# Layer-0 attention: low-part splits of the first output-weight units and the per-group output split moved from GpSimd to the Vector engine

A Trainium2 kernel in raw Bass, reviewed for correctness before it was run.

## The reference

~~~python
import jax, jax.numpy as jnp
from jax import lax
import numpy as np
D_MODEL = 1024
BATCH = 1
SEQ = 512
DEPTH = 2
GRID_W = 64
CTX_LEN = 256
N_EVEN = (DEPTH + 1) // 2
N_ODD = DEPTH // 2
HEAD_DIM = 64
BLK = 128
POOL_WINDOWS = (2, 4, 8, 16)
POOL_GROUPS = 4
POOL_CH = D_MODEL // 2
POOL_GC = POOL_CH // POOL_GROUPS
B_HEADS = (D_MODEL // 2) // HEAD_DIM
B_KV = B_HEADS // 4
WINDOW = 128
AB_IN = POOL_CH + (B_HEADS + 2 * B_KV) * HEAD_DIM
C_HEADS = D_MODEL // HEAD_DIM
C_KV = C_HEADS // 4
C_IN = (C_HEADS + 2 * C_KV) * HEAD_DIM
D_FF = (8 * D_MODEL // 3) // 128 * 128
ROPE_BASE = 10000.0
EPS = 1e-6
NEG = -1e30
kernel_name = "hybrid_pool_window_global_convffn_dit"
def rms_norm(x, g):
    xf = x.astype(jnp.float32)
    y = xf * lax.rsqrt(jnp.mean(xf * xf, axis=-1, keepdims=True) + EPS)
    return (y * g.astype(jnp.float32)).astype(x.dtype)
def rope_tables(T):
    rows = T // GRID_W
    row = jnp.repeat(jnp.arange(rows), GRID_W).astype(jnp.float32)
    col = jnp.tile(jnp.arange(GRID_W), rows).astype(jnp.float32)
    n_freq = HEAD_DIM // 4
    freqs = ROPE_BASE ** (-jnp.arange(n_freq, dtype=jnp.float32) / n_freq)
    ang = jnp.concatenate([row[:, None] * freqs, col[:, None] * freqs], axis=-1)
    return jnp.cos(ang), jnp.sin(ang)
def apply_rope(x, cos, sin):
    half = HEAD_DIM // 2
    T = x.shape[1]
    shp = (1, T) + (1,) * (x.ndim - 3) + (half,)
    c, s = cos.reshape(shp), sin.reshape(shp)
    xf = x.astype(jnp.float32)
    x1, x2 = xf[..., :half], xf[..., half:]
    return jnp.concatenate([x1 * c - x2 * s, x2 * c + x1 * s], axis=-1).astype(x.dtype)
def attend(q, k, v, mask=None, sink=None):
    s = jnp.einsum('bqhgd,bkhd->bhgqk', q, k).astype(jnp.float32) * (HEAD_DIM ** -0.5)
    if mask is not None:
        s = jnp.where(mask, s, NEG)
    m = jnp.max(s, axis=-1, keepdims=True)
    if sink is not None:
        sk = sink.astype(jnp.float32)[None, :, :, None, None]
        m = jnp.maximum(m, sk)
    e = jnp.exp(s - m)
    den = jnp.sum(e, axis=-1, keepdims=True)
    if sink is not None:
        den = den + jnp.exp(sk - m)
    p = (e / den).astype(v.dtype)
    return jnp.einsum('bhgqk,bkhd->bqhgd', p, v)
def windowed_latent_attention(q, k, v, kc, vc, sink):
    B, T = q.shape[:2]
    nb = T // BLK
    pad = ((0, 0), (BLK, BLK), (0, 0), (0, 0))
    kp, vp = jnp.pad(k, pad), jnp.pad(v, pad)
    qi = jnp.arange(BLK)[:, None]
    ki = jnp.arange(3 * BLK)[None, :]
    ctx_ok = jnp.ones((BLK, kc.shape[1]), dtype=bool)
    def block(n):
        start = n * BLK
        qb = lax.dynamic_slice_in_dim(q, start, BLK, axis=1)
        kb = jnp.concatenate([lax.dynamic_slice_in_dim(kp, start, 3 * BLK, axis=1), kc], axis=1)
        vb = jnp.concatenate([lax.dynamic_slice_in_dim(vp, start, 3 * BLK, axis=1), vc], axis=1)
        qpos = start + qi
        kpos = start - BLK + ki
        band = (jnp.abs(qpos - kpos) <= WINDOW) & (kpos >= 0) & (kpos < T)
        mask = jnp.concatenate([band, ctx_ok], axis=1)
        return attend(qb, kb, vb, mask, sink)
    out = lax.map(block, jnp.arange(nb))
    return jnp.moveaxis(out, 0, 1).reshape(B, T, -1)
def global_latent_attention(q, k_all, v_all):
    B, T = q.shape[:2]
    nb = T // BLK
    def block(n):
        qb = lax.dynamic_slice_in_dim(q, n * BLK, BLK, axis=1)
        return attend(qb, k_all, v_all)
    out = lax.map(block, jnp.arange(nb))
    return jnp.moveaxis(out, 0, 1).reshape(B, T, -1)
def pool_mix(u, w, scale):
    B, T = u.shape[:2]
    uf = u.astype(jnp.float32)
    cs = jnp.concatenate([jnp.zeros_like(uf[:, :1]), jnp.cumsum(uf, axis=1)], axis=1)
    t = jnp.arange(T)
    means = []
    for g, win in enumerate(POOL_WINDOWS):
        lo = jnp.clip(t - win // 2, 0, T)
        hi = jnp.clip(t + win // 2, 0, T)
        cnt = (hi - lo).astype(jnp.float32)[None, :, None]
        means.append((cs[:, hi, g] - cs[:, lo, g]) / cnt)
    pooled = jnp.stack(means, axis=2)
    d = (pooled - uf).astype(u.dtype)
    y = jnp.einsum('btgc,gce->btge', d, w).reshape(B, T, POOL_CH)
    return y * scale
def split_ab(p):
    B, T = p.shape[:2]
    o = POOL_CH
    u = p[..., :o].reshape(B, T, POOL_GROUPS, POOL_GC)
    q = p[..., o:o + B_HEADS * HEAD_DIM].reshape(B, T, B_KV, B_HEADS // B_KV, HEAD_DIM)
    o += B_HEADS * HEAD_DIM
    k = p[..., o:o + B_KV * HEAD_DIM].reshape(B, T, B_KV, HEAD_DIM)
    o += B_KV * HEAD_DIM
    v = p[..., o:o + B_KV * HEAD_DIM].reshape(B, T, B_KV, HEAD_DIM)
    return u, q, k, v
def mixer_ab(h, hc, w_in, w_out, pool_w, pool_scale, sink, cos, sin, need_ctx):
    u, q, k, v = split_ab(h @ w_in)
    uc, qc, kc, vc = split_ab(hc @ w_in)
    q, k = apply_rope(q, cos, sin), apply_rope(k, cos, sin)
    a = windowed_latent_attention(q, k, v, kc, vc, sink)
    y = jnp.concatenate([pool_mix(u, pool_w, pool_scale), a], axis=-1) @ w_out
    yc = None
    if need_ctx:
        B, L = hc.shape[:2]
        ac = attend(qc, kc, vc, None, sink).reshape(B, L, -1)
        yc = jnp.concatenate([pool_mix(uc, pool_w, pool_scale), ac], axis=-1) @ w_out
    return y, yc
def split_c(p, q_g, k_g):
    B, T = p.shape[:2]
    o = C_HEADS * HEAD_DIM
    q = p[..., :o].reshape(B, T, C_KV, C_HEADS // C_KV, HEAD_DIM)
    k = p[..., o:o + C_KV * HEAD_DIM].reshape(B, T, C_KV, HEAD_DIM)
    o += C_KV * HEAD_DIM
    v = p[..., o:o + C_KV * HEAD_DIM].reshape(B, T, C_KV, HEAD_DIM)
    return rms_norm(q, q_g), rms_norm(k, k_g), v
def mixer_c(h, hc, w_qkv, w_out, q_g, k_g, cos, sin, need_ctx):
    q, k, v = split_c(h @ w_qkv, q_g, k_g)
    qc, kc, vc = split_c(hc @ w_qkv, q_g, k_g)
    q, k = apply_rope(q, cos, sin), apply_rope(k, cos, sin)
    k_all = jnp.concatenate([k, kc], axis=1)
    v_all = jnp.concatenate([v, vc], axis=1)
    y = global_latent_attention(q, k_all, v_all) @ w_out
    yc = None
    if need_ctx:
        B, L = hc.shape[:2]
        yc = attend(qc, kc, vc).reshape(B, L, -1) @ w_out
    return y, yc
def conv_ffn(h, w_up, conv_w, conv_b, w_down):
    u = h @ w_up
    up = jnp.pad(u, ((0, 0), (1, 1), (0, 0)))
    u = up[:, :-2] * conv_w[0] + up[:, 1:-1] * conv_w[1] + up[:, 2:] * conv_w[2] + conv_b
    a, b = jnp.split(u, 2, axis=-1)
    return (jax.nn.gelu(a) * b) @ w_down
def ada_params(cvec, w, b):
    return jnp.split(jax.nn.silu(cvec) @ w + b, 6, axis=-1)
def pre_mod(x, g, shift, scale):
    return rms_norm(x, g) * (1 + scale) + shift
def post_add(x, y, g, gate):
    return x + gate * rms_norm(y, g)
def setup_inputs(seed: int = 0) -> dict:
    key = jax.random.key(seed)
    ks = jax.random.split(key, 24)
    f32 = jnp.float32
    D = D_MODEL
    def nrm(k, shape, s):
        return jax.random.normal(k, shape, f32) * s
    return {
        "x": nrm(ks[0], (BATCH, SEQ, D), 1.0),
        "c": nrm(ks[1], (BATCH, D), 1.0),
        "ctx": nrm(ks[2], (BATCH, CTX_LEN, D), 1.0),
        "c_ctx": nrm(ks[3], (D,), 1.0),
        "ada_w": nrm(ks[4], (DEPTH, D, 6 * D), 0.5 * D ** -0.5),
        "ada_b": nrm(ks[5], (DEPTH, 6 * D), 0.02),
        "mix_pre_g": 1.0 + nrm(ks[6], (DEPTH, D), 0.02),
        "mix_post_g": 1.0 + nrm(ks[7], (DEPTH, D), 0.02),
        "ffn_pre_g": 1.0 + nrm(ks[8], (DEPTH, D), 0.02),
        "ffn_post_g": 1.0 + nrm(ks[9], (DEPTH, D), 0.02),
        "ab_w_in": nrm(ks[10], (N_EVEN, D, AB_IN), D ** -0.5),
        "ab_w_out": nrm(ks[11], (N_EVEN, POOL_CH + B_HEADS * HEAD_DIM, D), D ** -0.5),
        "pool_w": nrm(ks[12], (N_EVEN, POOL_GROUPS, POOL_GC, POOL_GC), POOL_GC ** -0.5),
        "pool_scale": 1.0 + nrm(ks[13], (N_EVEN, POOL_CH), 0.1),
        "sink_logit": nrm(ks[14], (N_EVEN, B_KV, B_HEADS // B_KV), 0.5),
        "c_w_qkv": nrm(ks[15], (N_ODD, D, C_IN), D ** -0.5),
        "c_w_out": nrm(ks[16], (N_ODD, C_HEADS * HEAD_DIM, D), D ** -0.5),
        "c_q_g": 1.0 + nrm(ks[17], (N_ODD, HEAD_DIM), 0.02),
        "c_k_g": 1.0 + nrm(ks[18], (N_ODD, HEAD_DIM), 0.02),
        "ffn_w_up": nrm(ks[19], (DEPTH, D, 2 * D_FF), D ** -0.5),
        "ffn_conv_w": nrm(ks[20], (DEPTH, 3, 2 * D_FF), 3 ** -0.5),
        "ffn_conv_b": nrm(ks[21], (DEPTH, 2 * D_FF), 0.02),
        "ffn_w_down": nrm(ks[22], (DEPTH, D_FF, D), D_FF ** -0.5),
    }
def reference(x, c, ctx, c_ctx, ada_w, ada_b, mix_pre_g, mix_post_g, ffn_pre_g, ffn_post_g,
              ab_w_in, ab_w_out, pool_w, pool_scale, sink_logit,
              c_w_qkv, c_w_out, c_q_g, c_k_g,
              ffn_w_up, ffn_conv_w, ffn_conv_b, ffn_w_down):
    T = x.shape[1]
    cos, sin = rope_tables(T)
    xc = ctx
    for l in range(DEPTH):
        need_ctx = l < DEPTH - 1
        sh1, sc1, g1, sh2, sc2, g2 = [m[:, None, :] for m in ada_params(c, ada_w[l], ada_b[l])]
        csh1, csc1, cg1, csh2, csc2, cg2 = ada_params(c_ctx, ada_w[l], ada_b[l])
        h = pre_mod(x, mix_pre_g[l], sh1, sc1)
        hc = pre_mod(xc, mix_pre_g[l], csh1, csc1)
        i = l // 2
        if l % 2 == 0:
            y, yc = mixer_ab(h, hc, ab_w_in[i], ab_w_out[i], pool_w[i], pool_scale[i], sink_logit[i],
                             cos, sin, need_ctx)
        else:
            y, yc = mixer_c(h, hc, c_w_qkv[i], c_w_out[i], c_q_g[i], c_k_g[i], cos, sin, need_ctx)
        x = post_add(x, y, mix_post_g[l], g1)
        f = conv_ffn(pre_mod(x, ffn_pre_g[l], sh2, sc2), ffn_w_up[l], ffn_conv_w[l], ffn_conv_b[l], ffn_w_down[l])
        x = post_add(x, f, ffn_post_g[l], g2)
        if need_ctx:
            xc = post_add(xc, yc, mix_post_g[l], cg1)
            fc = conv_ffn(pre_mod(xc, ffn_pre_g[l], csh2, csc2), ffn_w_up[l], ffn_conv_w[l], ffn_conv_b[l], ffn_w_down[l])
            xc = post_add(xc, fc, ffn_post_g[l], cg2)
    return x
_drawn_inputs = setup_inputs
def setup_inputs(seed=0):
    import zlib
    import numpy as np
    out = dict(_drawn_inputs(seed))
    spreads = {}
    factors = {'mix_pre_g': 7.853,
     'mix_post_g': 6.608,
     'ffn_pre_g': 5.258,
     'ffn_post_g': 7.096,
     'sink_logit': 8.0,
     'c_q_g': 8.0,
     'c_k_g': 8.0,
     'ffn_conv_b': 5.403}
    for name, (base, spread) in spreads.items():
        noise = np.random.default_rng([zlib.crc32(name.encode()), seed]).standard_normal(out[name].shape)
        drawn = base * np.exp(spread * noise) if base else spread * noise
        out[name] = __import__('jax').numpy.asarray(drawn.astype(out[name].dtype))
    for name, factor in factors.items():
        out[name] = (out[name] * factor).astype(out[name].dtype)
    return out
~~~

## The kernel before

This version passed the check below.

Parts that the change does not touch are left out, as marked.

~~~python
from contextlib import ExitStack
import concourse.bass as bass
from concourse import mybir
F32 = mybir.dt.float32
F32R = mybir.dt.float32r
BF16 = mybir.dt.bfloat16
ALU = mybir.AluOpType
ACT = mybir.ActivationFunctionType
AX_X = mybir.AxisListType.X
P = 128
BANK = 512
D = 1024
KC = D // P
SEQ, CTX = 512, 256
LAT_T, CTX_T = SEQ // P, CTX // P
ALL_T = LAT_T + CTX_T
TOK = SEQ + CTX
HD = 64
GROUP = 4
POOL_CH = D // 2
POOL_WINDOWS = (2, 4, 8, 16)
PAD = max(POOL_WINDOWS) // 2
UBUF = SEQ + CTX + 4 * PAD
B_HEADS, B_KV = 8, 2
C_HEADS, C_KV = 16, 4
DFF = (8 * D // 3) // 128 * 128
FT = DFF // P
EPS = 1e-6
SCALE = HD ** -0.5
STREAMS = ((0, SEQ), (SEQ, CTX))
PADDED = ((PAD, SEQ), (SEQ + 3 * PAD, CTX))
RAW = 3
UNITS = {"proj0": 12, "out0": 8, "up0": 2 * FT, "down0": 2 * FT,
         "proj1": 12, "out1": 8, "up1": 2 * FT, "down1": FT}
RINGS = {"proj": 4, "out": 4, "up": 3, "down": 3}
FIRST_UNIT = {}
# ... lines 37 to 40 left out
VEC_ROWS = 52
ADA0_PAIRS = 2 * KC
ADA0_SLOTS = 5
C_AT = 6
CONV_ROWS = 3 * 2 * FT
BIAS_ROWS = 2 * 2 * FT
PROJ = {
# ... lines 48 to 59 left out
INTERLEAVE = ("S0 S1 F E0 D0 C S2 E1 C F D1 C E2 S3 D2 C C E3 D3 F C F".split(),
              "S0 S1 F F E0 D0 C C E1 S2 C D1 C E2 S3 D2 C C E3 D3 F".split())
OUT_DONE = (4, 3)
def fill_ada():
    at = {}
    for p in range(ADA0_PAIRS):
        at.setdefault(p + 7 if p >= 12 else 4 * (p // 3) + p % 3 + 4, []).append(("A", p, 0))
    slot = max(at) + 1
    at[slot] = [("P", 0, 0)]
    for n, (half, what) in enumerate((h, w) for w in "ZU" for h in range(2)):
        at[slot + 1 + 2 * n] = [(what, half, 0)]
        at[slot + 2 + 2 * n] = [(what.lower(), half, 0)]
    return at, slot + 9
def fill_steps(l):
    if l == 0:
        at, slot = fill_ada()
        at[0], at[1] = [("M", 2, 0), ("M", 3, 0)], [("m", 2, 0), ("m", 3, 0)]
        at.setdefault(7, []).append(("H", 0, 0))
        at.setdefault(11, []).append(("H", 1, 0))
        at[slot - 8].append(("H", 2, 0))
        at[slot - 6].append(("H", 3, 0))
        for n in range(OUT_DONE[0]):
            for u in range(4):
                at.setdefault(slot + 5 * n + u, []).append(("W", n, (2 * u, 2 * u + 1)))
            at.setdefault(slot + 5 * n + 4, []).append(("Y", n, 0))
        return at
    at = {3 * u + 2: [("H", u, 0)] for u in range(4)}
    for n in range(OUT_DONE[1]):
        first = 3 * (C_KV * n + 5) + 2
        for k in range(KC):
            at.setdefault(first + k, []).append(("W", n, (k,)))
        at.setdefault(first + KC + 1, []).append(("Y", n, 0))
    return at
BEHIND = 2
PT = BEHIND + 1
def attention_steps(groups, order, fill):
    steps, turned = [], []
    slots = order.count("C")
    filled = 0
    def product():
        g, i = turned.pop(0)
        steps.append(("V", g, i))
        if i == len(groups[g][2]) - 1:
            steps.append(("O", g, 0))
    for g in range(len(groups) + 1):
        n = len(groups[g - 1][2]) if g else 0
        at = {c * slots // n: c for c in range(n)}
        slot = 0
        for token in order:
            if token == "C":
                if slot in at:
                    steps.append(("T", g - 1, at[slot]))
                    turned.append((g - 1, at[slot]))
                    if len(turned) > BEHIND:
                        product()
                slot += 1
            elif token == "F":
                steps += fill.get(filled, [])
                filled += 1
            elif g < len(groups):
                steps.append((token[0], g, int(token[1])))
    assert filled > max(fill)
    while turned:
        product()
    return steps
SCORE_W = (5 * P, 6 * P)
def key_pieces(keys):
    out = []
    for i, t in enumerate(keys):
        if out and out[-1][1] + out[-1][2] == t * P and (i * P) % BANK:
            out[-1][2] += P
        else:
            out.append([i * P, t * P, P])
    return out
def hybrid_backbone_kernel(nc, x_in, c, ctx_in, c_ctx, ada_w, ada_b, mix_pre_g, mix_post_g, ffn_pre_g,
# ... lines 135 to 138 left out
    with es:
        cursor = [(nc.sbuf_base + 63) // 64 * 64]
        def sb(name, shape, dt=F32, at=None):
            size = 2 if dt == BF16 else 4
            for s in shape[1:]:
                size *= s
            size = (size + 63) // 64 * 64
            if at is None:
                at = cursor[0]
                cursor[0] += size
# ... lines 149 to 155 left out
        hT_lo = keep("hT_lo", [P, KC, TOK], F32R)
        raw = keep("raw", [P, RAW, 1024])
        split_at = cursor[0]
        w_hi = keep("w_hi", [P, 4, 1024], F32R)
# ... lines 160 to 245 left out
        ow_end, a = sb("ow_end", [P, 2, 1024], F32R, a)
        tops.append(a)
        ada0_at = region + 4 * (B_HEADS * TOK + 2 * B_KV * TOK + 2 * ALL_T * B_KV * HD)
        ada0_w = [sb(f"ada0_w{i}", [P, D], F32, ada0_at + i * KB4)[0] for i in range(ADA0_SLOTS)]
# ... lines 250 to 264 left out
        gelu, a = sb("gelu", [P, TOK], F32, a)
        tops.append(a)
        tail_g = [sb(f"tail_g{i}", [P, 3, TOK], F32R, region + 12 * TOK * i)[0] for i in range(2)]
        last_g = [sb(f"last_g{i}", [P, SEQ], F32R, region + 4 * TOK * i)[0] for i in range(2)]
        hT_at = split_at - RAW * 4096 - 2 * KC * TOK * 4
        y0d, b = sb("y0d", [P, ALL_T, BANK], F32, hT_at)
        sqjd, b = sb("sqjd", [P, 2, BANK], F32, b)
# ... lines 272 to 275 left out
        assert b <= hT_at + 2 * KC * TOK * 4
        assert hT_at + 2 * KC * TOK * 4 + RAW * 4096 == split_at
        assert max(tops) <= nc.sbuf_usable_end, (tops, nc.sbuf_usable_end)
        ps = es.enter_context(nc.psum_tensor("ps", [P, 8, BANK], F32))
# ... lines 280 to 282 left out
        def sem(name):
            return es.enter_context(nc.semaphore(name))
# ... lines 285 to 288 left out
        store_done = sem("store_done")
        landed = [sem(f"w_landed{i}") for i in range(RAW)]
        hi_split = sem("w_hi_split")
        lo_split = sem("w_lo_split")
        used = {k: sem(f"{k}_w_used") for k in UNITS if not k.startswith("out")}
        closed = {k: sem(f"{k}_closed") for k in ("pe", "act", "dve", "pool")}
        sems = {}
        def s(name):
            if name not in sems:
                sems[name] = sem(name)
            return sems[name]
# ... lines 300 to 321 left out
        def load_unit(sp, phase, m, src, width, turn=0, per_turn=0):
            n = FIRST_UNIT[phase] + m
            if n >= RAW:
                sp.wait_ge(lo_split, turn * per_turn + (n - RAW + 1))
            sp.dma_start(raw_view(n % RAW, src, width), src).then_inc(landed[n % RAW], 16)
        def raw_view(slot, src, width):
            v = raw[:, slot, 0:width]
            return v if len(src.shape) == 2 else v.rearrange("p (k n) -> p k n", k=src.shape[1])
        def four(ap):
            return ap.rearrange("p (a n) -> p a n", a=4)
        def out_w(l, part, u, k0=0, k1=2):
            if l == 1 and u < 2:
                gap = (hT_hi, hT_lo)[u]
                return gap[:, 4 * part + 2 * k0:4 * part + 2 * k1, SEQ:TOK]
            if l == 0:
                w = (ow_end[:, part, :], ow_gate[:, part, :], ow_ada[:, part, :], ow_ada[:, 2 + part, :])[u]
            else:
                w = (None, None, ow_x[:, part, :], ow_end[:, part, :])[u]
            return w[:, k0 * BANK:k1 * BANK].rearrange("p (a n) -> p a n", n=BANK // 2)
        def out_split_hi(act, l, u):
            n = FIRST_UNIT[f"out{l}"] + u
            act.wait_ge(landed[n % RAW], 16 * (n // RAW + 1))
            if l == 0 and u >= 2:
                act.wait_ge(s("ada0_mm"), ADA0_PAIRS)
            nc.scalar.activation(out_w(l, 0, u), four(raw[:, n % RAW, :]), ACT.Copy).then_inc(hi_split, 1)
        def out_split_lo(pool, l, u):
            n = FIRST_UNIT[f"out{l}"] + u
            pool.wait_ge(hi_split, n + 1)
            nc.gpsimd.tensor_tensor(out_w(l, 1, u), four(raw[:, n % RAW, :]), out_w(l, 0, u).bitcast(F32),
                                    ALU.subtract).then_inc(lo_split, 1)
        def out_half0(pe, l, t, k, acc):
            tt = slice(t * P, (t + 1) * P)
            u, kk = divmod(k, 2)
            outp = acc.rearrange("p (a n) -> p a n", a=2)
            return mm3(outp, hT_hi[:, k, tt], hT_lo[:, k, tt], out_w(l, 0, u, kk, kk + 1), out_w(l, 1, u, kk, kk + 1),
                       k == 0, k == KC - 1)
        def query_half(c):
            u, i = divmod(c, 2)
            return 2 * (u % 2) + i, BANK * (u < 2)
        def halves(phase, m):
            return phase == "proj0" and m >= 8
        def split_to(part, phase, m, width):
            if halves(phase, m):
                slot, c0 = query_half(2 * (m - 8))
                return part[:, slot:slot + 2, c0:c0 + BANK]
            c0 = BANK if phase == "down0" and m >= 2 * FT - 3 else 0
            return part[:, unit_slot(phase, m), c0:c0 + width]
        def split_from(phase, m, width):
            v = raw[:, (FIRST_UNIT[phase] + m) % RAW, 0:width]
            return v.rearrange("p (a n) -> p a n", a=2) if halves(phase, m) else v
        def split_hi(act, phase, m, width, turn=0, per_turn=0, free=True):
            n = FIRST_UNIT[phase] + m
            act.wait_ge(landed[n % RAW], turn * (16 * per_turn // RAW) + 16 * (n // RAW + 1))
            if halves(phase, m):
                act.wait_ge(used[phase], 2 * (m - 8) + 2)
            elif free:
                ring = RINGS[phase[:-1]]
                act.wait_ge(used[phase], turn * per_turn + (m - ring + 1))
            nc.scalar.activation(split_to(w_hi, phase, m, width), split_from(phase, m, width),
                                 ACT.Copy).then_inc(hi_split, 1)
        def split_lo(pool, phase, m, width, turn=0, per_turn=0, by=nc.gpsimd):
            n = FIRST_UNIT[phase] + m
            pool.wait_ge(hi_split, turn * per_turn + (n + 1))
            by.tensor_tensor(split_to(w_lo, phase, m, width), split_from(phase, m, width),
                             split_to(w_hi, phase, m, width).bitcast(F32), ALU.subtract).then_inc(lo_split, 1)
        def wait_split(pe, phase, m, turn=0, per_turn=0):
# ... lines 388 to 420 left out
        def setup_tensor(pe):
            pe.wait_ge(rows_landed, 16 * 6)
            for n, (t, r) in enumerate(((0, VEC_ROWS), (1, CONV_ROWS), (2, CONV_ROWS), (3, BIAS_ROWS))):
                if n == 1:
                    pe.wait_ge(s("conv_landed"), 16 * 4)
                nc.tensor.transpose(bank(n, r), vecs[0:r, t, :], ident[0:r, 0:r]).then_inc(s("rows_turned"), 1)
            close(pe, "pe")
        SETUP_DVE = 5
        SETUP_DONE = 12
        def setup_vector(dve):
# ... lines 431 to 438 left out
            dve.wait_ge(s("exp_c"), 1)
            nc.vector.tensor_scalar(silu[:, 1, :], silu[:, 0, :], 1.0, None, ALU.add).then_inc(s("setup_dve"), 1)
            dve.wait_ge(s("setup_dve"), 7)
            nc.vector.reciprocal(silu[:, 0, :], silu[:, 1, :]).then_inc(s("setup_dve"), 1)
# ... lines 443 to 457 left out
        ADA_RING = 4
        START_MACS = 8
        START_RING = 4
# ... lines 461 to 524 left out
        START_BANK, START_TURNED = 6, 7
# ... lines 526 to 607 left out
        def x_normed(dve, tag, t):
            dve.wait_ge(s("norm_rms"), norm_base(tag, "rms") + 2 * t + 2)
            nc.vector.tensor_scalar(xn[:, t, :], x[:, t, :], xrms[:, t:t + 1], None, ALU.mult).then_inc(s("norm_xn"), 1)
        NORM_RING = {"mix0": 2, "mix1": 3}
        def norm_chunk(tag, k):
# ... lines 613 to 633 left out
        def late_vector(dve):
# ... lines 635 to 639 left out
            nc.vector.tensor_copy(mask_b[:, :, :], mask_f[:, :, :]).then_inc(s("late_dve"), 1)
            nc.vector.tensor_scalar(nsink[:, :], nsink[:, :], -1.0, None, ALU.mult).then_inc(s("late_dve"), 1)
            nc.vector.tensor_copy(pw_hi[:, :, :], pw[:, :, :]).then_inc(s("late_dve"), 1)
            dve.wait_ge(s("late_dve"), 4)
# ... lines 644 to 717 left out
        U_BANK = (6, 4, 0, 2)
        U_FIRST = 2
        KV_FIRST = 2
        ACC_BANKS = ((0, 1), (6, 7, 4, 5, 0, 1))
        TURN_LAG = (2, 3)
# ... lines 723 to 941 left out
        QUERY_SPLITS = {1: 8, 2: 9, ALL_T - 1: 11}
        DIFFERENCE_AFTER = (0, 2, 6, 8)
        def window_sums(pool, windows):
            for f in windows:
                pool.wait_ge(s("u_read"), 2 * f + 2)
                src, reach = ubuf[:, f, :], 1
                for step in range(f + 1):
# ... lines 949 to 957 left out
                    elif f:
                        pool.wait_ge(s("pool_d32"), 3 * f)
                    nc.gpsimd.tensor_tensor(dst[:, lo:hi], a, b, ALU.add).then_inc(s("win_sum"), 1)
                    src = dst
                    reach += max(1, 2 ** step)
        def proj_pool(pool, l, before):
# ... lines 964 to 968 left out
            for gi, (kind, _, width, nt, _) in enumerate(PROJ[l]):
                if kind == "pool":
                    nc.gpsimd.memset(ubuf[:, :, :], 0.0).then_inc(s("u_zeroed"), 1)
                    for i in range(4):
                        split_lo(pool, phase, m, unit_width(l, m))
# ... lines 974 to 987 left out
        def proj_vector(dve, l, before):
# ... lines 989 to 993 left out
            if l:
                dve.wait_ge(s("gain_landed"), 2 * 16)
                nc.vector.tensor_scalar(qk_gain[:, 0, :], qk_gain[:, 0, :], SCALE, None, ALU.mult).then_inc(s("qk_tab"), 1)
                dve.wait_ge(s("qk_tab"), 1)
                for i in range(4):
# ... lines 999 to 1002 left out
            for n, (gi, kind, t, heads, h0) in enumerate(tiles):
                W = heads * HD
# ... lines 1005 to 1083 left out
        def pool_difference(dve, f):
            acc = sums[:, f % 2, :]
            dve.wait_ge(s("win_sum"), (f + 1) * (f + 2) // 2)
            for v, (p0, w) in enumerate(PADDED):
                e = acc[:, p0:p0 + w]
                ends = e.rearrange("p (a n) -> p a n", n=PAD)[:, 0:w // PAD:w // PAD - 1, :]
# ... lines 1090 to 1107 left out
        def attn_setup(l):
            groups = attention_groups(l)
            first = [0]
            for g in groups:
                first.append(first[-1] + len(g[2]))
            return groups, attention_steps(groups, INTERLEAVE[l], fill_steps(l)), first
        mx, negm, den, rden, esink = (small[:, i, :] for i in range(5))
        def scores(l, h, width):
# ... lines 1116 to 1118 left out
        O_BANK, FILL_BANK = 6, 7
        FIRST_HALF_BANKS = ((1, FILL_BANK), (FILL_BANK,))
# ... lines 1121 to 1172 left out
            kk = slice(4 * half, 4 * half + 4)
            for v in range(2):
                nc.vector.tensor_copy(add_col[:, 1, v, kk], turned[:, ada_row(0, 3, v), :])
                op = nc.vector.scalar_tensor_tensor(out=mul_col[:, 1, v, kk], in0=turned[:, ada_row(0, 4, v), :], scalar=1.0,
                                                    in1=cols[:, 16 + 4 * half:20 + 4 * half], op0=ALU.add, op1=ALU.mult)
            op.then_inc(s("ada0_columns"), 1)
            if half:
                rows = slice(ADA0_ROW, ADA0_ROW + ADA0_ROWS)
                nc.vector.tensor_tensor(gate_rows[rows, :], gate_rows[rows, :], ada0_post[rows, :],
                                        ALU.mult).then_inc(s("gates_made0"), 1)
        def attn_tensor(pe, l, last_turn):
            groups, steps, first = attn_setup(l)
            q_t = (q0T[:, :, :], qT[:, :].rearrange("p (h n) -> p h n", h=C_HEADS))[l]
            k_t = (k0T, kT)[l]
            v_hl = (v0, v1)[l]
            per = 2 if l == 0 else 1
            per_tile = len([g for g in groups if g[1] == 0])
            for kind, g, i in steps:
                if kind in "APZUWYHzuMm":
                    if kind == "M":
                        pool_product(pe, g)
                    elif kind == "A":
                        if g == 0:
                            pe.wait_ge(s("pool_out"), 16)
                        ada0_products(pe, g)
                    elif kind == "Z":
                        ada0_fold(pe, g)
                    elif kind == "U":
                        ada0_turn(pe, g)
                    elif kind == "W":
                        for k in i:
                            if g == 0 and k % 2 == 0:
                                wait_split(pe, f"out{l}", k // 2)
                            if k == 0 and g >= len(FIRST_HALF_BANKS[l]):
                                pe.wait_ge(s(f"mixpost{l}_ysq"), g - len(FIRST_HALF_BANKS[l]) + 1)
                            if k == 0 and g == 0 and l == 0:
                                pe.wait_ge(s("ada0_columns"), 2)
# ... lines 1210 to 1214 left out
                    continue
                j, n, keys, masks = groups[g]
                if kind == "S":
                    h = 4 * g + i
                    if h >= 2:
                        pe.wait_ge(s(f"exp_done{l}"), per * (h - 2) + 1)
                    elif h == 0:
                        pe.wait_ge(s(f"turned_read{l}"), rope_plan(l)[1][ALL_T + 1])
                    else:
# ... lines 1224 to 1228 left out
                    for part in range(2):
                        for p0, k0, w in pieces:
                            mm = nc.tensor.matmul(sc[:, p0:p0 + w], lhs, k_t[:, part, j, k0:k0 + w],
                                                  start=part == 0 and p0 % BANK == 0, stop=part == 1,
                                                  skip_group_check=True)
                    for c, t in enumerate(keys):
                        if t in masks:
                            mm = nc.tensor.matmul(sc[:, c * P:(c + 1) * P], ident_b[:, :], mask_b[:, masks[t], :],
                                                  start=False, stop=True, skip_group_check=True)
                    mm.then_inc(s(f"scores{l}"), 1)
                elif kind == "T":
                    cg = first[g] + i
                    pe.wait_ge(s(f"prob_norm{l}"), 4 * g + 4)
# ... lines 1242 to 1245 left out
                                                 probs(l)[:, g % 2, h, i * P:(i + 1) * P], ident[:, :])
                    mm.then_inc(s(f"prob_turned{l}"), 1)
                elif kind == "V":
                    cg = first[g] + i
                    pe.wait_ge(s(f"pT_lo{l}"), cg + 1)
                    if i == 0 and g:
                        pe.wait_ge(s(f"o_read{l}"), 2 * g)
                        pe.wait_ge(s(f"o_sum{l}"), 2 * g)
                    vt = v_hl[:, keys[i], j, :, :].rearrange("p a d -> p (a d)")
                    nc.tensor.matmul(bank(O_BANK), vt, pT_hi[:, cg % PT, :], start=i == 0, stop=False,
                                     skip_group_check=True)
                    mm = nc.tensor.matmul(bank(O_BANK), vt, pT_lo[:, cg % PT, :], start=False,
                                          stop=i == len(keys) - 1, skip_group_check=True)
                    mm.then_inc(s(f"pv{l}"), 1)
            close(pe, "pe")
        def attn_scalar(act, l):
            groups, steps, first = attn_setup(l)
            for kind, g, i in steps:
                if kind in "APZUWYHzuMm":
                    if kind == "m":
                        pool_hi(act, g)
                    elif kind == "H":
                        out_split_hi(act, l, g)
                    elif kind == "P":
                        act.wait_ge(s("ada0_mm"), ADA0_PAIRS)
                        nc.scalar.activation(ada0_part[:, :], bank(FILL_BANK), ACT.Copy).then_inc(s("ada0_part"), 1)
                    elif kind == "Y":
                        act.wait_ge(s(f"mixpost{l}_acc"), g + 1)
                        acc = first_half_acc(l, g)
                        first_half_scalar(act, f"mixpost{l}", four(acc), y0_tile(l, g))
                        act.wait_ge(s(f"mixpost{l}_y0"), g + 1)
                        nc.scalar.activation(acc, acc, ACT.Square,
                                             accum_out=ssum[:, 0, g:g + 1]).then_inc(s(f"mixpost{l}_ysq"), 1)
                    continue
                j, n, keys, masks = groups[g]
                h = 4 * g + i
                if kind == "E":
                    act.wait_ge(s(f"smax{l}"), h + 1)
                    W = len(keys) * P
# ... lines 1285 to 1287 left out
                    if l == 0:
                        nc.scalar.activation(esink[:, h:h + 1], nsink[:, GROUP * j + i:GROUP * j + i + 1], ACT.Exp,
                                             bias=negm[:, h:h + 1], scale=-1.0).then_inc(s(f"exp_done{l}"), 1)
                elif kind == "T":
                    cg = first[g] + i
                    act.wait_ge(s(f"prob_turned{l}"), cg + 1)
                    if cg >= PT:
                        act.wait_ge(s(f"pv{l}"), cg - PT + 1)
                    nc.scalar.activation(pT_hi[:, cg % PT, :], bank(4 + cg % 2), ACT.Copy).then_inc(s(f"pT_hi{l}"), 1)
                elif kind == "O":
                    if g == len(groups) - 1:
                        act.wait_ge(s(f"prob_turned{l}"), first[-1])
                        for m in (4, 5):
# ... lines 1301 to 1311 left out
            for n in range(len(out) - 2):
                if out[n][0] == "T" and out[n + 2][0] == "O":
                    out[n:n + 3] = [out[n + 2], out[n], out[n + 1]]
            return out
        def attn_vector(dve, l):
            groups, steps, first = attn_setup(l)
            steps = outputs_first(steps)
            dve.wait_ge(s(f"qk_steps{l}"), rope_plan(l)[0][-1])
            nden = 2 if l == 0 else 1
            def denominator(h):
                dve.wait_ge(s(f"exp_done{l}"), nden * h + nden)
                d = den
                if l == 0:
                    nc.vector.tensor_tensor(rden[:, h:h + 1], den[:, h:h + 1], esink[:, h:h + 1],
                                            ALU.add).then_inc(s(f"rden{l}"), 1)
                    dve.wait_ge(s(f"rden{l}"), 2 * h + 1)
                    d = rden
                nc.vector.reciprocal(rden[:, h:h + 1], d[:, h:h + 1]).then_inc(s(f"rden{l}"), 1)
            for kind, g, i in steps:
                if kind in "APZUWYHzuMm":
                    if kind == "m":
                        pool_lo(dve, g)
                    elif kind == "z":
                        ada0_bias_add(dve, g)
                    elif kind == "u":
                        ada0_columns(dve, g)
                    continue
                j, n, keys, masks = groups[g]
                h = 4 * g + i
                if kind == "S":
                    if l == 0 and h == 1:
                        pool_lo(dve, 1)
                    dve.wait_ge(s(f"scores{l}"), h + 1)
                    sc = scores(l, h, len(keys) * P)
                    if l == 0:
                        nc.vector.reduce_max(mx[:, h:h + 1], sc, AX_X).then_inc(s("smax_raw"), 1)
                        dve.wait_ge(s("smax_raw"), h + 1)
                        nc.vector.scalar_tensor_tensor(out=negm[:, h:h + 1], in0=mx[:, h:h + 1], scalar=-SCALE,
                                                       in1=nsink[:, GROUP * j + i:GROUP * j + i + 1],
                                                       op0=ALU.mult, op1=ALU.min).then_inc(s("smax0"), 1)
                    else:
                        nc.vector.tensor_reduce(negm[:, h:h + 1], sc, AX_X, ALU.max, negate=True).then_inc(s("smax1"), 1)
                elif kind == "D":
                    denominator(h)
                elif kind == "T":
                    cg = first[g] + i
                    dve.wait_ge(s(f"pT_hi{l}"), cg + 1)
                    nc.vector.tensor_tensor(pT_lo[:, cg % PT, :], bank(4 + cg % 2), pT_hi[:, cg % PT, :].bitcast(F32),
                                            ALU.subtract).then_inc(s(f"pT_lo{l}"), 1)
                elif kind == "O":
                    if g == len(groups) - 1:
                        split_lo(dve, f"out{l}", 4, 1024, by=nc.vector)
                    dve.wait_ge(s(f"pv{l}"), first[g + 1])
                    if g >= 2:
                        dve.wait_ge(s(f"o_split{l}"), 2 * (g - 1))
                    src = ps[0:HD, O_BANK, :].rearrange("p (a b n) -> p a b n", a=2, b=2)
                    for odd in range(2):
                        nc.vector.tensor_copy(o_tmp[64 * odd:64 * odd + 64, g % 2, :, :],
                                              src[:, :, odd, :]).then_inc(s(f"o_sum{l}"), 1)
                    if g == len(groups) - 1:
                        for m in (5, 6):
                            split_lo(dve, f"out{l}", m, 1024, by=nc.vector)
                        dve.wait_ge(s(f"o_split{l}"), 2 * g)
                        split_output(dve, l, groups, g)
            close(dve, "dve")
        def split_output(eng, l, groups, g):
            j, n = groups[g][0:2]
            c_first = 4 if l == 0 else 0
            eng.wait_ge(s(f"o_sum{l}"), 2 * g + 2)
            eng.wait_ge(s(f"o_read{l}"), 2 * g + 2)
            eng.tensor_tensor(o_tmp[:, g % 2, :, :], o_tmp[:, g % 2, :, :], o_low[:, g % 2, :, :],
                              ALU.add).then_inc(s(f"o_added{l}"), 1)
            eng.wait_ge(s(f"o_added{l}"), g + 1)
            cc = slice(c_first + 2 * j, c_first + 2 * j + 2)
            tt = slice(n * P, (n + 1) * P)
            eng.tensor_copy(hT_hi[:, cc, tt], o_tmp[:, g % 2, :, :]).then_inc(s(f"o_split{l}"), 1)
            eng.wait_ge(s(f"o_split{l}"), 2 * g + 1)
            eng.tensor_tensor(hT_lo[:, cc, tt], o_tmp[:, g % 2, :, :], hT_hi[:, cc, tt].bitcast(F32),
                              ALU.subtract).then_inc(s(f"o_split{l}"), 1)
        def attn_pool(pool, l):
            groups, steps, first = attn_setup(l)
            per = 2 if l == 0 else 1
            for kind, g, i in steps:
                if kind in "APZUWYHzuMm":
                    if kind == "H":
                        out_split_lo(pool, l, g)
                    continue
                j, n, keys, masks = groups[g]
                if kind == "D":
                    h = 4 * g + i
                    pool.wait_ge(s(f"rden{l}"), per * (h + 1))
                    pr = probs(l)[:, g % 2, i, 0:len(keys) * P]
                    nc.gpsimd.tensor_scalar(pr, pr, rden[:, h:h + 1], 1.0, ALU.mult,
                                            ALU.mult).then_inc(s(f"prob_norm{l}"), 1)
                elif kind == "O" and g < len(groups) - 1:
                    split_output(pool, l, groups, g)
            close(pool, "pool")
        gate_copy = (nc.dram_tensor("gate_copy0", (8, D), F32, kind="Internal").ap(),
                     nc.dram_tensor("gate_copy1", (2, D), F32, kind="Internal").ap())
        GATE_COPIES = (1, 3)
        def gate_out(sp, l):
            sp.wait_ge(s(f"gates_made{l}"), 1)
            if l == 0:
                sp.dma_start(gate_copy[0][:, :], gate_rows[ADA0_ROW:ADA0_ROW + 8, :]).then_inc(s("gates_out"), 16)
            else:
                for sub in range(2):
                    r = ada_row(1, (2, 5)[sub], 0)
                    sp.dma_start(gate_copy[1][sub, :].rearrange("(h n) -> h n", n=BANK), gate_rows[r:r + 33:32, 0:BANK]
                                 ).then_inc(s("gates_out"), 16)
        def gate_in(sp, l, sub):
            sp.wait_ge(s("gates_out"), 16 * GATE_COPIES[l])
            for v in range(1 if l else 2):
                row = sub if l else 6 * sub + v
# ... lines 1425 to 1436 left out
        def square_scalar(act, tag, half, t, nt, src, sqj_):
            i = square_at(tag, nt, half, t)
            if i >= 2:
                act.wait_ge(s(f"{tag}_ysq"), i - 1)
            nc.scalar.activation(four(sqj_[:, i % 2, :]), src, ACT.Square,
                                 accum_out=ssum[:, half, t:t + 1]).then_inc(s(f"{tag}_ysq"), 1)
        def post_root(pool, tag, nt, t):
            pool.wait_ge(s(f"{tag}_ysq"), square_at(tag, nt, 1, t) + 1)
            nc.gpsimd.tensor_tensor(ssum[:, 0, t:t + 1], ssum[:, 0, t:t + 1], ssum[:, 1, t:t + 1],
                                    ALU.add).then_inc(s(f"{tag}_yr"), 1)
            pool.wait_ge(s(f"{tag}_yr"), 3 * t + 1)
            nc.gpsimd.tensor_scalar(ssum[:, 0, t:t + 1], ssum[:, 0, t:t + 1], 1.0 / D, EPS, ALU.mult,
                                    ALU.add).then_inc(s(f"{tag}_yr"), 1)
            pool.wait_ge(s(f"{tag}_yr"), 3 * t + 2)
            nc.gpsimd.tensor_tensor(rms[:, t:t + 1], ssum[:, 0, t:t + 1], minus_half[:, 0:1],
                                    ALU.pow).then_inc(s(f"{tag}_yr"), 1)
        def post_pool(pool, tag, nt, then):
# ... lines 1454 to 1463 left out
        def post_count(nt, t, step, tag=""):
            if tag == "ffnpost1":
                return 4 * t + step + 1
            if tag == "mixpost1":
                place = t % 2 + 1 if step == 1 else 2 * (t % 2) + step + 1
                return first_halves(nt, t, tag) + 6 * (t // 2) + place
            return first_halves(nt, t, tag) + 3 * t + step
        def first_half_gate(dve, tag, nt, t, y0_):
            dve.wait_ge(s(f"{tag}_ysq"), square_at(tag, nt, 0, t) + 1)
            nc.vector.tensor_tensor(y0_(t), y0_(t), four(gate[:, int(t >= LAT_T), 0:BANK]),
                                    ALU.mult).then_inc(s(f"{tag}_post"), 1)
        def first_half_vector(dve, tag, nt, y0_):
# ... lines 1476 to 1483 left out
        def post_add(dve, tag, nt, t, y0, y1):
            dve.wait_ge(s(f"{tag}_yr"), 3 * t + 3)
            dve.wait_ge(s(f"{tag}_post"), post_count(nt, t, 1, tag))
            for half, y in enumerate((y0, four(y1))):
                xv = four(x[:, t, half * BANK:(half + 1) * BANK])
                nc.vector.scalar_tensor_tensor(out=xv, in0=y, scalar=rms[:, t:t + 1], in1=xv,
                                               op0=ALU.mult, op1=ALU.add).then_inc(s(f"{tag}_post"), 1)
        def post_vector(dve, tag, nt, acc_of, y0_, temps, then):
            for t in range(nt):
                y1 = temps[t % 2][:, :]
                post_gate(dve, tag, nt, t, acc_of(t), y1)
                post_add(dve, tag, nt, t, y0_(t), y1)
                if then and t and not by_scalar(then, nt, t - 1):
                    x_normed(dve, then, t - 1)
            if then:
# ... lines 1499 to 1507 left out
        OUT_BANKS = ((1, 3, 0, 2, 4, 5, 1, 3), (0, 2, 4, 1, 3))
        TURN_BANKS = (6, 7, 5)
        TURN_BEHIND = ({6: (0,), 7: (1, 2)}, {3: (0,), 4: (1,), 5: (2,)})
        MID_TILES = (((0, 1, 2, 3), (4, 5)), ((0, 1), (2, 3)))
# ... lines 1512 to 1548 left out
        def out_tensor(pe, l, nt):
# ... lines 1550 to 1556 left out
            for n, batch in enumerate(batches):
# ... lines 1558 to 1561 left out
                for k in range(KC):
# ... lines 1563 to 1580 left out
                    for j in TURN_BEHIND[l].get(k, ()) if last else ():
                        if j == 0:
                            pe.wait_ge(s(f"o_read{l}"), 2 * len(groups))
                            pe.wait_ge(s(f"o_sum{l}"), 2 * len(groups))
                            pe.wait_ge(s(f"{tag}_ysq"), OUT_DONE[l])
                        mid_turn(pe, l, j)
# ... lines 1587 to 1772 left out
        DOWN_WIDTH = (BANK, D)
        TURN = 6
        TURNS = 2 * FT // TURN
        MAC_AT = 2
# ... lines 1777 to 1840 left out
        def up_scalar(act, l, nt):
            phase = f"up{l}"
            T = nt * P
# ... lines 1844 to 1879 left out
        def up_vector(dve, l, nt):
            streams = STREAMS[:1 if nt == LAT_T else 2]
            T = nt * P
# ... lines 1883 to 1922 left out
        DTURNS = FT // 3
        DOWN_TAIL = 6
# ... lines 1925 to 1989 left out
        def down_activation(act, l, nt, m, i, first=False):
            T = nt * P
# ... lines 1992 to 2031 left out
        def down_remainder(dve, l, nt, half, m, i, first=False):
            T = nt * P
# ... lines 2034 to 2144 left out
        NT = {0: ALL_T, 1: LAT_T}
# ... lines 2146 to 2200 left out
        def _(pool):
            nc.gpsimd.memset(start_bias[:, :], 0.0).then_inc(s("bias_cleared"), 1)
            close(pool, "pool")
            start_pool(pool)
# ... lines 2205 to 2229 left out
def shape_constants():
# ... lines 2231 to 2239 left out
    rope[0, :SEQ] = np.tile(np.cos(ang), 2)
    rope[1, :SEQ] = np.tile(np.sin(ang), 2)
# ... lines 2242 to 2251 left out
_INS = ["x", "c", "ctx", "c_ctx", "ada_w", "ada_b", "mix_pre_g", "mix_post_g", "ffn_pre_g", "ffn_post_g",
        "ab_w_in", "ab_w_out", "pool_w", "pool_scale", "sink_logit", "c_w_qkv", "c_w_out", "c_q_g", "c_k_g",
        "ffn_w_up", "ffn_conv_w", "ffn_conv_b", "ffn_w_down"]
def kernel(**inputs):
# ... lines 2256 to 2261 left out
    args = [nc.dram_tensor(n, a.shape, mybir.dt.from_np(a.dtype), kind="ExternalInput").ap()
            for n, a in arrays.items()]
    args.append(nc.dram_tensor("out_dram", (1, SEQ, D), F32, kind="ExternalOutput").ap())
# ... lines 2265 to 2268 left out
~~~

## The change

In layer 0 the GpSimd engine normalises the probabilities. It also splits the first four output-projection weight units and all but the last group's attention output. The change moves both splits to the Vector engine, so that GpSimd is left with the normalisation and the turn products do not wait behind it. The weight splits become fill steps `h`, placed shortly after their `H` steps. Each group's output split is remembered in `owed` and issued after the next denominator, when the scalar engine should have read its half. Layer 1 keeps the old arrangement.

~~~diff
--- before.py
+++ after.py
@@ -77,8 +77,10 @@
         at.setdefault(7, []).append(("H", 0, 0))
         at.setdefault(11, []).append(("H", 1, 0))
         at[slot - 8].append(("H", 2, 0))
         at[slot - 6].append(("H", 3, 0))
+        for u, place in enumerate((8, 12, slot - 7, slot - 4)):
+            at.setdefault(place, []).append(("h", u, 0))
         for n in range(OUT_DONE[0]):
             for u in range(4):
                 at.setdefault(slot + 5 * n + u, []).append(("W", n, (2 * u, 2 * u + 1)))
             at.setdefault(slot + 5 * n + 4, []).append(("Y", n, 0))
@@ -343,12 +345,12 @@
             act.wait_ge(landed[n % RAW], 16 * (n // RAW + 1))
             if l == 0 and u >= 2:
                 act.wait_ge(s("ada0_mm"), ADA0_PAIRS)
             nc.scalar.activation(out_w(l, 0, u), four(raw[:, n % RAW, :]), ACT.Copy).then_inc(hi_split, 1)
-        def out_split_lo(pool, l, u):
+        def out_split_lo(pool, l, u, by=nc.gpsimd):
             n = FIRST_UNIT[f"out{l}"] + u
             pool.wait_ge(hi_split, n + 1)
-            nc.gpsimd.tensor_tensor(out_w(l, 1, u), four(raw[:, n % RAW, :]), out_w(l, 0, u).bitcast(F32),
+            by.tensor_tensor(out_w(l, 1, u), four(raw[:, n % RAW, :]), out_w(l, 0, u).bitcast(F32),
                                     ALU.subtract).then_inc(lo_split, 1)
         def out_half0(pe, l, t, k, acc):
             tt = slice(t * P, (t + 1) * P)
             u, kk = divmod(k, 2)
@@ -1187,9 +1189,9 @@
             v_hl = (v0, v1)[l]
             per = 2 if l == 0 else 1
             per_tile = len([g for g in groups if g[1] == 0])
             for kind, g, i in steps:
-                if kind in "APZUWYHzuMm":
+                if kind in "APZUWYHhzuMm":
                     if kind == "M":
                         pool_product(pe, g)
                     elif kind == "A":
                         if g == 0:
@@ -1260,9 +1262,9 @@
             close(pe, "pe")
         def attn_scalar(act, l):
             groups, steps, first = attn_setup(l)
             for kind, g, i in steps:
-                if kind in "APZUWYHzuMm":
+                if kind in "APZUWYHhzuMm":
                     if kind == "m":
                         pool_hi(act, g)
                     elif kind == "H":
                         out_split_hi(act, l, g)
@@ -1326,12 +1328,15 @@
                                             ALU.add).then_inc(s(f"rden{l}"), 1)
                     dve.wait_ge(s(f"rden{l}"), 2 * h + 1)
                     d = rden
                 nc.vector.reciprocal(rden[:, h:h + 1], d[:, h:h + 1]).then_inc(s(f"rden{l}"), 1)
+            owed = None
             for kind, g, i in steps:
-                if kind in "APZUWYHzuMm":
+                if kind in "APZUWYHhzuMm":
                     if kind == "m":
                         pool_lo(dve, g)
+                    elif kind == "h":
+                        out_split_lo(dve, l, g, by=nc.vector)
                     elif kind == "z":
                         ada0_bias_add(dve, g)
                     elif kind == "u":
                         ada0_columns(dve, g)
@@ -1352,8 +1357,11 @@
                     else:
                         nc.vector.tensor_reduce(negm[:, h:h + 1], sc, AX_X, ALU.max, negate=True).then_inc(s("smax1"), 1)
                 elif kind == "D":
                     denominator(h)
+                    if owed is not None:
+                        split_output(nc.vector, l, groups, owed)
+                        owed = None
                 elif kind == "T":
                     cg = first[g] + i
                     dve.wait_ge(s(f"pT_hi{l}"), cg + 1)
                     nc.vector.tensor_tensor(pT_lo[:, cg % PT, :], bank(4 + cg % 2), pT_hi[:, cg % PT, :].bitcast(F32),
@@ -1367,11 +1375,15 @@
                     src = ps[0:HD, O_BANK, :].rearrange("p (a b n) -> p a b n", a=2, b=2)
                     for odd in range(2):
                         nc.vector.tensor_copy(o_tmp[64 * odd:64 * odd + 64, g % 2, :, :],
                                               src[:, :, odd, :]).then_inc(s(f"o_sum{l}"), 1)
+                    if l == 0 and g < len(groups) - 1:
+                        owed = g
                     if g == len(groups) - 1:
                         for m in (5, 6):
                             split_lo(dve, f"out{l}", m, 1024, by=nc.vector)
+                        if owed is not None:
+                            split_output(nc.vector, l, groups, owed)
                         dve.wait_ge(s(f"o_split{l}"), 2 * g)
                         split_output(dve, l, groups, g)
             close(dve, "dve")
         def split_output(eng, l, groups, g):
@@ -1391,10 +1403,10 @@
         def attn_pool(pool, l):
             groups, steps, first = attn_setup(l)
             per = 2 if l == 0 else 1
             for kind, g, i in steps:
-                if kind in "APZUWYHzuMm":
-                    if kind == "H":
+                if kind in "APZUWYHhzuMm":
+                    if kind == "H" and l:
                         out_split_lo(pool, l, g)
                     continue
                 j, n, keys, masks = groups[g]
                 if kind == "D":
@@ -1402,9 +1414,9 @@
                     pool.wait_ge(s(f"rden{l}"), per * (h + 1))
                     pr = probs(l)[:, g % 2, i, 0:len(keys) * P]
                     nc.gpsimd.tensor_scalar(pr, pr, rden[:, h:h + 1], 1.0, ALU.mult,
                                             ALU.mult).then_inc(s(f"prob_norm{l}"), 1)
-                elif kind == "O" and g < len(groups) - 1:
+                elif kind == "O" and l and g < len(groups) - 1:
                     split_output(pool, l, groups, g)
             close(pool, "pool")
         gate_copy = (nc.dram_tensor("gate_copy0", (8, D), F32, kind="Internal").ap(),
                      nc.dram_tensor("gate_copy1", (2, D), F32, kind="Internal").ap())
~~~

## The check

The check is the build for the chip, then a run in the instruction-level simulator with its race detector on. The run must end, and the outputs must be finite and agree with the reference within bounds. The ways it can end:

A. it passes
B. a data race: two accesses to the same memory (SBUF, PSUM or DRAM) that nothing orders, a PSUM bank conflict among them
C. a semaphore race: a wait that different increments can meet, or an increment or clear that is not ordered with a wait and can change what the wait sees
D. deadlock or hang: instructions wait on each other for ever, whether the build finds the cycle, the simulator stops, or the run times out
E. NaN or inf turns up in an output or on the way
F. wrong values: finite, but they differ from the reference by more than the check allows
G. a read of memory that was never written or still holds another tile's data, or an access out of bounds
H. the build refuses the kernel: no space, an operand or instruction that the hardware rules do not allow, or a check of the builder such as low-precision accumulation
I. the chip stops the program with an error

## The review, before the run

**A lost or late `owed`.** One variable holds the pending group, so two `O` steps with no `D` between them would drop a split. With `BEHIND = 2`, `O(g-1)` is emitted in iteration g+1, at the second `T` of group g.
- With 4 or 5 keys the second `T` is at C slot 1, and D1 follows.
- A two-key context group has `c*6//2` = 0 and 3. Its second `T` is at slot 3, and D3 still follows.
- Layer 0 has 12 groups if they are the two KV heads over six tiles. `O(9)` then falls in iteration 11 and is paid at a `D` there. `O(10)` falls in iteration 12, which has no `D`, and the last-group branch pays it explicitly.
- `outputs_first` only moves `O` ahead of one `T`, so the pairing is kept.

**Output buffers.** `O(g)` waits `o_split >= 2*(g-1)`, meaning groups up to g-2. Those were paid two iterations earlier, and for g = 11 the need is 20, reached in iteration 11. `split_output` still waits `o_sum`, `o_read`, `o_added` and `o_split` at 2g+1, so dependences now within the Vector engine are covered by semaphores. At the end, `split_output(10)` brings `o_split` to 22, which meets `dve.wait_ge(s(f"o_split{l}"), 2 * g)`. All layer-0 increments of `o_split` and `o_added` now come from one engine in order.

**Waits on the scalar engine.** The owed split waits `o_read >= 2g+2`. The scalar `O(g)` stands before the `D` that pays the debt and depends only on earlier steps. Before `split_output(10)` the Vector engine also waits for units 5 and 6 in `hi_split`. If PE waits per tile, it needs multiples of four (20, then 24), so delaying count 22 blocks nothing.

**Weight units.** `fill_ada` puts A at 4–6, 8–10, 12–14 and 16–22, P at 23, and returns 32. So `H` is at 7, 11, 24, 26 and `h` at 8, 12, 25, 28, each later than its `H`. PE first uses them at 32–35. Units are n = 12..15. `hi_split >= n+1` carries the landing, and for u >= 2 also the `ada0_mm` wait, through ACT to the Vector engine. Unit n+3 reloads a raw slot only after `lo_split >= n+1`.

**Order of `lo_split` increments.** GpSimd makes proj0's first eight increments. The Vector engine's first new one comes after attention starts, behind query products that waited for those splits. Units 4–6 were already on the Vector engine, so there is one hand-over fewer inside out0.

**Dispatch.** All four engine loops accept `h`, and only the vector loop acts on it. GpSimd skips `H` and `O` when `l` is 0, so nothing is done twice. Fill places reach 51, and 13 iterations of four F steps give 52.

**Operands.** Views are `[P,4,256]` on both sides, SBUF inputs start at partition 0, and `split_lo(..., by=nc.vector)` already uses this form. `split_output` already ran on the Vector engine for the last group. The fp32 arithmetic is unchanged. No new PSUM access is made. The skill page on DVE performance modes says that a pipeline drain does not protect a same-engine read after write; the retained waits supply that protection.

**Memory overlays.** `ow_gate`, `ow_end` and `ow_ada` reuse older memory. By fill 8 the Vector engine has waited `pT_hi`, which follows `prob_turned` and `prob_norm`, so earlier GpSimd work is ordered before it.

**Least trusted place.** The sync engine's load order is not shown. If unit n = 16, which needs `lo_split >= 14`, were queued ahead of ada pair 5, `h1` at fill 12 would sit behind the scores after A5, and a cycle could form. Loading the ring of ada pairs first closes no cycle. A second residue is GpSimd ending the phase earlier, but its later work hangs on `hi_split` or `ysq`.

A 0.85, B 0.04, C 0.03, D 0.05, E 0.005, F 0.01, G 0.005, H 0.005, I 0.005

Forecast: A

## The result

The version passed the check. It also gave the right result on a Trainium2 chip.

## An earlier try

An earlier version of this change deadlocked:

~~~text
DeadlockException: Deadlock detected!
simulate(): machine quiescent with 53 timeline(s) still parked — deadlock:
  core 0 I-11423: parked on SemWait { wait: SyncWait { sync_type: semaphore, id: 181, ant_name: Some("o_split0"), wait_mode: sem_ge_imm, wait_value: Some(22), wait_reg: None }, receive_overhead_ns: 11 }
  core 0 I-2492: parked on DeviceAcquire { device: Engine { engine: PE, component: WAIT_STAGE }, role: OTHER, parts: DeviceParts { mask: 65535, mode: 0 } }
  core 0 I-2492: parked on SemWait { wait: SyncWait { sync_type: semaphore, id: 181, ant_name: Some("o_split0"), wait_mode: sem_ge_imm, wait_value: Some(24), wait_reg: None }, receive_overhead_ns: 29 }
  core 0 I-2493: parked on DeviceAcquire { device: Engine { engine: PE, component: WAIT_STAGE }, role: OTHER, parts: DeviceParts { mask: 65535, mode: 0 } }
  core 0 I-2494: parked on DeviceAcquire { device: Engine { engine: PE, component: WAIT_STAGE }, role: OTHER, parts: DeviceParts { mask: 65535, mode: 0 } }
  core 0 I-2495: parked on DeviceAcquire { device: Engine { engine: PE, component: WAIT_STAGE }, role: OTHER, parts: DeviceParts { mask: 65535, mode: 0 } }
[cut]
~~~

From that version to this one:

~~~diff
--- before.py
+++ after.py
@@ -1375,18 +1375,20 @@
                     src = ps[0:HD, O_BANK, :].rearrange("p (a b n) -> p a b n", a=2, b=2)
                     for odd in range(2):
                         nc.vector.tensor_copy(o_tmp[64 * odd:64 * odd + 64, g % 2, :, :],
                                               src[:, :, odd, :]).then_inc(s(f"o_sum{l}"), 1)
                     if l == 0 and g < len(groups) - 1:
                         owed = g
                     if g == len(groups) - 1:
                         for m in (5, 6):
                             split_lo(dve, f"out{l}", m, 1024, by=nc.vector)
+                        if owed is not None:
+                            split_output(nc.vector, l, groups, owed)
                         dve.wait_ge(s(f"o_split{l}"), 2 * g)
                         split_output(dve, l, groups, g)
             close(dve, "dve")
         def split_output(eng, l, groups, g):
             j, n = groups[g][0:2]
             c_first = 4 if l == 0 else 0
             eng.wait_ge(s(f"o_sum{l}"), 2 * g + 2)
             eng.wait_ge(s(f"o_read{l}"), 2 * g + 2)
             eng.tensor_tensor(o_tmp[:, g % 2, :, :], o_tmp[:, g % 2, :, :], o_low[:, g % 2, :, :],
~~~

## Which parts matter

Each of these was run through the same check:

- the change without its part at lines 81 to 81 (from `for n in range(OUT_DONE[0]):`) of the kernel before: deadlocked ("DeadlockException: Deadlock detected! / simulate(): machine quiescent with 32 timeline(s) still parked — deadlock: /   core 0 I-11150: parked on SemWait { wait: SyncWait { sync_type: semaphore, id: 169, ant_name: Some("exp_done0"), wait_mode: sem_ge_imm, wait_value: Some(58), wait_reg: None }, receive_overhead_ns: 7 }")

## Why

The change moves work onto an engine that also waits for it, so the main risk is a missing increment.

**The owed split of the next-to-last group.** In layer 0, `owed` is paid only at a `D` step or in the last-group branch. With `BEHIND = 2`, `O(g-1)` is emitted at the second `T` of group g, in iteration g+1.
- The layer-0 order has six `C` slots. Four or five keys put the second `T` at slot 1, before D1. Two keys put it at slot 3, before D3. Every group up to 9 is therefore paid in the iteration of its `O`.
- With 12 groups, `O(10)` falls in iteration 12, which emits no `D`. The line `split_output(nc.vector, l, groups, owed)` in the last-group branch is the only payer left.

The earlier try lacked that line. It parked on `o_split0` at 22, which is `dve.wait_ge(s(f"o_split{l}"), 2 * g)` with g = 11. Ten groups give 20. No later line on any engine issued group 10's two increments, and the Vector engine, their only possible maker, was the waiter. PE stood behind it at 24. This was a missing increment, not a cycle between two engines.

**Place of the payment.** In this version the payment stands ahead of that wait in Vector order, so 22 is reached. Its own waits, `o_sum` and `o_read` at 2g+2, are met by the Vector copies and by the scalar engine's part of `O(10)`. Paying after the `wait_ge` would leave the same stall (not run).

**The low-part splits of weight units 0–3.** GpSimd now skips them through `if kind == "H" and l:`, so the `h` fill steps are the only issuers. The run without those steps deadlocked on `exp_done0` at 58.
- Among the printed waits, that even value is `denominator(28)`, since 2·28 + 2 = 58. It is the first head of group 7.
- Taking out0's units as n = 12..15, `lo_split` stays at 12. The load of n = 15 waits `lo_split >= 13` in `load_unit`. The scalar step `H` 3 waits for that load in `landed`.
- `H` 3 is at fill 26, the third `F` of iteration 6, which is after D3 of group 6. On the scalar engine it stands ahead of E0 of group 7, the step that would raise `exp_done0` to 58.

The printed message names only the last link. The rest is read from the code, and it fits the number.

**Order of the fills.** `fill_ada` returns 32. `H` is at 7, 11, 24 and 26, and `h` at 8, 12, 25 and 28. PE's first use is at 32 to 35. Each `h` thus follows its `H`, and `pool.wait_ge(hi_split, n + 1)` orders the two engines. An `h` placed ahead of its `H` could leave the Vector engine waiting inside a chain that the scalar engine needs (not run).

**Buffers.** `o_tmp` has two slots. `O(g)` waits `o_split >= 2*(g-1)`, and group g-2 was paid two iterations earlier (for g = 11, group 9 in iteration 11). Keeping `o_added` and `o_split` as real waits orders the add, the copy and the subtract, which in layer 0 now all sit on the Vector engine.

**Not settled.** The scalar side of `O`, the sync engine's load order and the unit numbering are partly left out. That they fit together is shown by the clean run, not by printed lines. Why the payment is put after the denominator is not tested.

## On a chip

The version also gave the right result on a Trainium2 chip. That run does not show that every possible engine timing behaves as it did. The Trainium skill's page "VectorE: DVE Perf Modes" says that the pipeline drain does not make a Vector read after a Vector write safe, and that a semaphore removed the stale reads it measured. The code keeps those waits in `split_output`, but no chip run without them is shown.

## The review in hindsight

The forecast was right. The deciding step was the count of where the last payments fall: "`O(10)` falls in iteration 12, which has no `D`, and the last-group branch pays it explicitly", joined with "`split_output(10)` brings `o_split` to 22". The earlier try deadlocked at exactly that wait and that value, so the review tested the place that mattered.

Its remark that PE would need 20 and then 24 also agrees with the parked PE wait at 24.

On the weight units it gave the two facts that explain the second failing run. Only the vector loop acts on `h`, and a raw slot is reloaded only after the matching `lo_split` count. It did not follow them through to the scalar engine, and it had no need to, because the `h` steps are present.

The place it trusted least, the sync engine's load order, lies in lines left out. The clean run closed that doubt. No real flaw shows.

## What to carry to other kernels

When work moves to another engine and is deferred by a "pay at the next step" variable, walk the last trips of the loop by number: the final debt may have no paying step, and a wait on the same engine that needs it then never ends. When the old engine's issue is switched off, check that the replacement steps are really in the schedule, because a missing increment can park engines far from it. Here, by the reading above, the four lost `lo_split` counts stopped a weight load, then the scalar engine, and the run showed a wait on `exp_done0`.
